# A change to a kernel

A Trainium2 kernel in raw Bass. Each change is traced through the code before it is run; then its result is given, and at the end why.

## The inputs

From the reference program:

~~~python
D_MODEL = 1024
BATCH = 1
SEQ = 256
DEPTH = 4
N_MIXERS = 3
FOX_HEADS = 16
FOX_HEAD_DIM = D_MODEL // FOX_HEADS
Q_BLOCK = 128
S5_GROUP = 16
S5_GROUPS = D_MODEL // S5_GROUP
S5_STATE = 64
SCAN_CHUNK = 128
POOL_WINDOWS = (2, 4, 8, 16)
POOL_GROUP = D_MODEL // len(POOL_WINDOWS)
D_FF = ((8 * D_MODEL + 3 * 256 - 1) // (3 * 256)) * 256
DN_ALPHA = (2.0 * DEPTH) ** 0.25
DN_BETA = (8.0 * DEPTH) ** -0.25
LN_EPS = 1e-5
N_FOX = (DEPTH + 2) // 3
N_S5 = (DEPTH + 1) // 3
N_POOL = DEPTH // 3
kernel_name = "fox_s5_pool_interleaved_deepnorm"
_drawn_inputs = setup_inputs
def setup_inputs(seed: int = 0) -> dict:
    key = jax.random.key(seed)
    ks = jax.random.split(key, 32)
    f32 = jnp.float32
    def nrm(k, shape, sc):
        return jax.random.normal(k, shape, f32) * sc
    d = D_MODEL
    a_im_base = math.pi * jnp.arange(S5_STATE, dtype=f32)
    return {
        "x": nrm(ks[0], (BATCH, SEQ, d), 1.0),
        "ln_g": 1.0 + nrm(ks[1], (DEPTH, 2, d), 0.02),
        "ln_b": nrm(ks[2], (DEPTH, 2, d), 0.02),
        "fox_w_qkv": nrm(ks[3], (N_FOX, d, 3 * d), d ** -0.5),
        "fox_w_f": nrm(ks[4], (N_FOX, d, FOX_HEADS), 0.1 * d ** -0.5),
        "fox_b_f": jax.random.uniform(ks[5], (N_FOX, FOX_HEADS), f32, 1.0, 6.0),
        "fox_w_o": nrm(ks[6], (N_FOX, d, d), DN_BETA * d ** -0.5),
        "s5_w_in": nrm(ks[7], (N_S5, d, d), d ** -0.5),
        "s5_a_re": -0.5 + nrm(ks[8], (N_S5, S5_GROUPS, S5_STATE), 0.01),
        "s5_a_im": a_im_base + nrm(ks[9], (N_S5, S5_GROUPS, S5_STATE), 0.01),
        "s5_log_dt": jax.random.uniform(ks[10], (N_S5, S5_GROUPS), f32, math.log(1e-3), math.log(1e-1)),
        "s5_b_re": nrm(ks[11], (N_S5, S5_GROUPS, S5_STATE, S5_GROUP), (2 * S5_GROUP) ** -0.5),
        "s5_b_im": nrm(ks[12], (N_S5, S5_GROUPS, S5_STATE, S5_GROUP), (2 * S5_GROUP) ** -0.5),
        "s5_c_re": nrm(ks[13], (N_S5, S5_GROUPS, S5_GROUP, S5_STATE), S5_STATE ** -0.5),
        "s5_c_im": nrm(ks[14], (N_S5, S5_GROUPS, S5_GROUP, S5_STATE), S5_STATE ** -0.5),
        "s5_d": nrm(ks[15], (N_S5, d), 1.0),
        "s5_w_glu": nrm(ks[16], (N_S5, d, 2 * d), DN_BETA * d ** -0.5),
        "s5_b_glu": nrm(ks[17], (N_S5, 2 * d), 0.02),
        "pool_w_in": nrm(ks[18], (N_POOL, d, d), d ** -0.5),
        "pool_w_grp": nrm(ks[19], (N_POOL, len(POOL_WINDOWS), POOL_GROUP, POOL_GROUP), POOL_GROUP ** -0.5),
        "pool_scale": 1.0 + nrm(ks[20], (N_POOL, d), 0.02),
        "pool_w_out": nrm(ks[21], (N_POOL, d, d), DN_BETA * d ** -0.5),
        "ffn_w1": nrm(ks[22], (DEPTH, d, D_FF), d ** -0.5),
        "ffn_w3": nrm(ks[23], (DEPTH, d, D_FF), d ** -0.5),
        "ffn_w2": nrm(ks[24], (DEPTH, D_FF, d), DN_BETA * D_FF ** -0.5),
    }
def setup_inputs(seed=0):
    import zlib
    import numpy as np
    out = dict(_drawn_inputs(seed))
    spreads = {}
    factors = {'fox_w_f': 37.087,
     's5_a_re': 64.0,
     's5_a_im': 64.0,
     's5_log_dt': 64.0,
     's5_b_re': 64.0,
     's5_b_im': 64.0,
     's5_c_re': 64.0,
     's5_c_im': 64.0,
     's5_b_glu': 28.294,
     'pool_scale': 76.324}
    for name, (base, spread) in spreads.items():
        noise = np.random.default_rng([zlib.crc32(name.encode()), seed]).standard_normal(out[name].shape)
        drawn = base * np.exp(spread * noise) if base else spread * noise
        out[name] = __import__('jax').numpy.asarray(drawn.astype(out[name].dtype))
    for name, factor in factors.items():
        out[name] = (out[name] * factor).astype(out[name].dtype)
    return out
~~~

## The kernel

This version passes the check below. Parts that the changes do not touch are left out, as marked.

~~~python
from contextlib import ExitStack
import numpy as np
import concourse.bass as bass
from concourse import mybir
F32 = mybir.dt.float32
F32R = mybir.dt.float32r
I32 = mybir.dt.int32
ALU = mybir.AluOpType
ACT = mybir.ActivationFunctionType
AX_X = mybir.AxisListType.X
P = 128
SEQ = 256
D = 1024
KC = D // P
TM = SEQ // P
HALF = 512
# ... lines 17 to 29 left out
SPL = 4
EXT = 4
# ... lines 32 to 54 left out
def constants():
# ... lines 56 to 66 left out
    for w, win in enumerate(WINDOWS):
        c[:, C_INV + 16 * w:C_INV + 16 * w + 16] = 1.0 / np.minimum(np.arange(1, 17), win)
    return c
def build(nc, t, layers=DEPTH, last_ffn=True):
# ... lines 71 to 80 left out
    def ring():
        first, more = list(range(SPL)), list(range(SPL, SPL + EXT))
        order = first + more[:2]
        place, before, held = [], [], {}
        for c in range(n_tiles):
            if c == QA_OUT:
                order = order[:2] + more[2:] + order[2:]
            if c == CT_LEFT:
                order = [p for p in order if p in first]
            if c == G0:
                order = first
# ... lines 92 to 104 left out
    place, before = ring()
    with ExitStack() as ctx:
# ... lines 107 to 113 left out
        bank = [ctx.enter_context(nc.psum_tensor(f"bank{i}", [P, HALF], F32)) for i in range(8)]
# ... lines 115 to 118 left out
        x_tm = sb("x_tm", [P, TM, D])
        with ExitStack() as inner:
            xboth = inner.enter_context(nc.sbuf_tensor("xboth", [P, KC, 2, SEQ], F32R))
        xhi, xlo = xboth[:, :, 0, :], xboth[:, :, 1, :]
        toepA = sb("toepA", [P, GROUPS // 2, P])
        swapped_n, = overlay(("swapped_n", [P, HALF], F32))
# ... lines 125 to 131 left out
        turn_sb = sb("turn_sb", [P, 2, HALF])
        stats = sb("stats", [P, 2, 6])
        mv = sb("mv", [P, TM, 2])
        std = sb("std", [P, TM, 1])
        rstd = sb("rstd", [P, TM, 1])
# ... lines 137 to 160 left out
        ka, vt, sc, pT, ones, wf_hi, wf_lo = overlay(
            ("ka", [KQ, HEADS, SEQ], F32), ("vt", [P, TM, D], F32),
# ... lines 163 to 171 left out
        one_row = xhi[:, 2, 0:P]
# ... lines 173 to 179 left out
        h_tm = [slot[0][:, m * SEQ:(m + 1) * SEQ] for m in range(TM)]
        def hi_of(c):
            p = place[c]
            return whi[:, p, :] if p < SPL else ext_hi[:, p - SPL, :] if p < SPL + EXT else far_hi[:, :]
        def lo_of(c):
            p = place[c]
            return wlo[:, p, :] if p < SPL else ext_lo[:, p - SPL, :] if p < SPL + EXT else far_lo[:, :]
        def wide_count(l, c):
            return (l - 1) * (FCH - 2) + c - 1
        def up_at(c):
            return 2 * c if c < 3 else 3 * c - 1 if c < FCH - 2 else 2 * c + FCH - 4
        def down_at(c):
            return 6 + c if c < 2 else 3 * c + 4 if c < FCH - 4 else T_FFN - FCH + c
        def acc_banks(kind):
            return [bank[4], bank[5], bank[2], bank[3]] if kind == "fox" else bank[0:4]
        def toep_of(g):
            return toepA[:, g, :] if g < GROUPS // 2 else BT[:, g - GROUPS // 4, :]
        def after_fox(n):
            return n >= 0 and n % 2 == 0 and MIXERS[n // 2] == "fox"
        def xn_at(n, m, b):
            banks = [bank[6], bank[7], bank[0], bank[1]] if after_fox(n) else bank[4:8]
# ... lines 201 to 206 stand in the diff
        raw_landed = [sem(f"raw_landed{i}") for i in range(RAW)]
        w_hi, w_lo, w_used = sem("w_hi"), sem("w_lo"), sem("w_used")
        small_landed, cst_landed, prm_landed, id_landed = sem("small_landed"), sem("cst_landed"), sem("prm_landed"), sem("id_landed")
        qa0_rows = sem("qa0_rows")
        wfhi_sb, wflo_sb, gate_c, mag_ready = sem("wfhi_sb"), sem("wflo_sb"), sem("gate_c"), sem("mag_ready")
        later_landed, x_landed, bglu_landed = sem("later_landed"), [sem("x0_landed"), sem("x1_landed")], sem("bglu_landed")
        ones_set, bhi_sb, blo_sb = sem("ones_set"), sem("bhi_sb"), sem("blo_sb")
        up1_lo, up3_lo, up1_sum = sem("up1_lo"), sem("up3_lo"), sem("up1_sum")
        sub_done, zeros_set = sem("sub_done"), sem("zeros_set")
        var_ready, std_ready = sem("var_ready"), sem("std_ready")
        xn_ready = [sem("xn0_ready"), sem("xn1_ready")]
        up_ps, hT_ps = sem("up_ps"), sem("hT_ps")
        xnT_ready, xhi_ready, xT_ready = sem("xnT_ready"), sem("xhi_ready"), sem("xT_ready")
        gb_landed = sem("gb_landed")
        silu_ready = sem("silu_ready")
# ... lines 222 to 249 left out
        u_tm = slot[0][:, :].rearrange("p (m d) -> p m d", m=TM)
# ... lines 251 to 269 left out
        pool_m = [slot[3][:, i * HALF:(i + 1) * HALF].rearrange("p (h c) -> p h c", h=2) for i in range(2)]
        pool_order = [6, 7, 4, 5, 2, 3, 0, 1]
        FIRST = [(wf[:, :, :, :], t["wf"]), (bf[:, :], t["bf"])]
        LATER = {0: [(dcol[:, :], t["s5_dcol"]), (pscale[:, :], t["pool_scale"])]}
        for i, (where, name) in enumerate(((1, "s5_B"), (1, "s5_B"), (3, "s5_C"), (3, "s5_C"))):
            part = slice(i % 2 * D, (i % 2 + 1) * D)
            LATER[2 * i + 1] = [(slot[where][:, part], t[name][:, part])]
        N_LATER = sum(len(v) for v in LATER.values())
        ctx.enter_context(nc.allow_low_precision(reason="float32r halves of float32 values"))
        block = ctx.enter_context(nc.Block())
        def toep_block(s, j, h):
            toep = t["toep"].rearrange("p (g n) -> p g n", g=GROUPS)
            return (toep[s * GC:(s + 1) * GC, 16 * j + 8 * h:16 * j + 8 * h + 8, s * GC:P], Msb[h][32 * j:32 * j + GC, :, 0:P - s * GC])
        @block.sync
        def _(sp):
            sp.dma_start(cst[:, 0:P], t["consts"][:, 0:P]).then_inc(id_landed, 16)
# ... lines 286 to 291 stand in the diff
                        sp.dma_start(dst, src).then_inc(small_landed, 16)
            def toep_load(j):
                dst = toepA[:, 16 * j:16 * j + 16, :] if j < 2 else BT[:, 16 * (j - 1):16 * (j - 1) + 16, :]
                sp.dma_start(dst, t["toep"][:, j * 2 * D:(j + 1) * 2 * D].rearrange("p (g n) -> p g n", g=16)).then_inc(tp_ld[j], 16)
            def u_moves(h):
                sp.wait_ge(u1_sb, h + 1)
                for j in (2 * h, 2 * h + 1):
                    sp.dma_start(U2[32 * j + 16:32 * j + 32, :, :], u_tm[:, 1, 256 * j:256 * j + 256]).then_inc(u2_ld[h], 16)
            def toep_moves(T0):
                sp.wait_ge(m_st, 16 * 40)
                sp.wait_ge(m_st_sp, 16 * 24)
                sp.wait_ge(w_used, T0 + KC)
                toep_load(0)
                toep_load(1)
                for j in (2, 3):
                    sp.wait_ge(by_n_ps, j)
                    toep_load(j)
                sp.wait_ge(by_n_ps, 4)
                for r in range(4):
                    at = r // 2 * D + r % 2 * HALF
                    sp.dma_start(bglu[32 * r:32 * r + 1, :], t["b_glu"][:, at:at + HALF]).then_inc(bglu_landed, 16)
# ... lines 313 to 327 left out
            for c in range(RAW, n_tiles):
                sp.wait_ge(w_lo, c - RAW + 1)
                for dst, src in LATER.get(c - KC - RAW, []):
                    sp.dma_start(dst, src).then_inc(later_landed, 16)
                if T1 <= c < T1 + KC:
                    h, k = (c - T1) // 4, T1 + 2 * ((c - T1) % 4)
                    sp.dma_start(raw[:, c % RAW, :].rearrange("p (k d) -> p k d", k=2),
                                 t["w"][k:k + 2, :, h * HALF:(h + 1) * HALF].rearrange("k p d -> p k d")).then_inc(raw_landed[c % RAW], 16)
                else:
                    sp.dma_start(raw[:, c % RAW, :], t["w"][tile_at(c)]).then_inc(raw_landed[c % RAW], 16)
                if c == T1 + RAW + 1:
                    sp.wait_ge(m_d, 1)
                    for s in range(5, STEP):
                        for j in range(4):
                            for h in range(2):
                                sp.dma_start(*toep_block(s, j, h)).then_inc(m_st_sp, 16)
# ... lines 344 to 348 left out
            sp.wait_ge(out_ready[1], 1)
            sp.dma_start(t["out"][P:SEQ, 0:HALF], x_tm[:, 1, 0:HALF]).then_inc(stored, 16)
        @block.gpsimd
        def _(pool):
# ... lines 353 to 403 left out
            def s5_turns():
# ... lines 405 to 411 left out
                for k in (1, 2, 4, 8, 16):
                    if 2 * k == NBLK:
                        pool.wait_ge(w_used, F0 + up_at(FCH - 4))
                    n_g = min(GROUPS, HALF // k)
                    for g0 in range(0, GROUPS, n_g):
                        gs = slice(g0, g0 + n_g)
                        bc = lambda v: v[:, gs].unsqueeze(2).to_broadcast([P, n_g, k])
                        e1, e2 = (slot[0][:, i * HALF:i * HALF + n_g * k].rearrange("p (g n) -> p g n", g=n_g) for i in range(2))
# ... lines 420 to 455 left out
        def _(act):
# ... lines 457 to 460 left out
                ins.then_inc(act_own, 1)
                act.wait_ge(act_own, own[0])
            def hi(c):
                act.wait_ge(raw_landed[c % RAW], 16 * (c // RAW + 1))
                if before[c] is not None:
                    act.wait_ge(w_used, before[c] + 1)
                if c in (QA_OUT + 2, QA_OUT + 3):
                    act.wait_ge(s_ps, HEADS)
                if c == FAR:
                    act.wait_ge(tables, 1)
                if CT_IN <= c < CT_IN + EXT:
                    act.wait_ge(y_ps, 4)
                nc.scalar.activation(hi_of(c), raw[:, c % RAW, :], ACT.Copy).then_inc(w_hi, 1)
            def hi_to(c):
                while nxt[0] <= min(c, n_tiles - 1):
# ... lines 476 to 492 stand in the diff
                if n == n_ln - 1:
                    deviation(n, 1)
                    return
                if last_gate is not None:
                    nc.scalar.preload_act_table(ACT.Sigmoid)
                    last_gate()
                    nc.scalar.preload_act_table(ACT.Sqrt)
                for b in range(4):
                    high(n, 0, b)
                hi_to(ahead)
                deviation(n, 1)
                if table is not None:
                    nc.scalar.preload_act_table(table)
                for b in range(4):
                    high(n, 1, b)
            def ffn(l, n):
# ... lines 509 to 512 left out
                def split_to(c):
                    hi_to(min(c, top))
# ... lines 515 to 517 left out
                def h_half(m):
                    act.wait_ge(hT_ps, TM * l + m + 1)
                    nc.scalar.activation(hhi[:, :, m * P:(m + 1) * P], bank[6 + m][:, 0:SEQ].rearrange("p (c t) -> p c t", c=2), ACT.Copy).then_inc(hhi_ready, 1)
                def wide_silu(c, used1, between):
                    act.wait_ge(w_used, used1)
                    nc.scalar.copy(up_part[0], bank[4][:, SEQ:HALF]).then_inc(up1_lo, 1)
# ... lines 524 to 527 left out
                    nc.scalar.copy(up_part[1], bank[5][:, SEQ:HALF]).then_inc(up3_lo, 1)
# ... lines 529 to 570 left out
            def fox(l, f):
# ... lines 572 to 575 left out
                for c in range(KC):
                    hi_to(T0 + c + 2 + (AHEAD if l > 0 else 0))
# ... lines 578 to 581 left out
                    if l == 0 and c in (3, 4, 6, 7):
                        i = (3, 4, 6, 7).index(c)
# ... lines 584 to 593 left out
                for j in range(2):
                    act.wait_ge(w_used, T0 + KC)
                    nc.scalar.copy(vt[:, 0, j * HALF:(j + 1) * HALF], bank[j][:, :]).then_inc(v_sb, 1)
                E1 = PAIRS * f
                E2 = HEADS * f
                for j in range(PAIRS + 2):
                    tq = T0 + KC + 2 * j
                    more = ahead_at(l, j)
                    if j == PAIRS:
                        hi_to(tq + 3 + more)
                    if j < PAIRS:
                        hi_to(tq + 2 + more)
# ... lines 606 to 608 left out
                        hi_to(tq + 3 + more)
# ... lines 610 to 625 left out
                for c in range(KC - 1):
                    hi_to(min(T0 + KC + 2 * PAIRS + c + 2 + ahead_at(l, PAIRS + c), T0 + T_FOX + AHEAD - 1))
            def s5(l, n):
                T0 = starts[l]
                def u_out(h):
                    act.wait_ge(u_ps, h + 1)
                    nc.scalar.copy(u_tm[:, 0, h * HALF:(h + 1) * HALF], bank[2 * h][:, :]).then_inc(u0_sb, 1)
# ... lines 633 to 642 left out
                def states_by_n(j):
                    act.wait_ge(by_n_ps, j + 1)
                    nc.scalar.copy(u_tm[:, j % 2, j // 2 * HALF:(j // 2 + 1) * HALF], bank[4 + j][:, :]).then_inc(by_n_sb, 1)
# ... lines 646 to 657 left out
                hi_to(T0 + 5)
                u_out(0)
                hi_to(T0 + 8)
# ... lines 661 to 666 left out
                hi_to(T0 + 9)
# ... lines 668 to 673 left out
                hi_to(T0 + 10)
# ... lines 675 to 678 left out
                hi_to(T0 + KC + 5)
# ... lines 680 to 689 left out
                def gated(j, m):
                    nc.scalar.activation(slot[1][:, (2 * j + m) * HALF:(2 * j + m + 1) * HALF], bank[4 - 4 * j + 2 * m + 1][:, :], ACT.Sigmoid).then_inc(sig_sb, 1)
                for j in range(2):
                    for c in range(KC):
                        hi_to(min(T0 + KC + j * KC + c + 2 + j * min(c, AHEAD), T0 + T_S5 + AHEAD - 1))
                    for m in range(TM):
# ... lines 696 to 708 left out
            def poolmix(l):
# ... lines 710 to 716 left out
                def z_high(k):
# ... lines 718 to 722 left out
                    nc.scalar.activation(xhi[:, q, :], bank[4 + k % 4][:, 0:SEQ], ACT.Copy, scale=pscale[:, q:q + 1]).then_inc(zhi_sb, 1)
                for i in range(KC):
                    p = i // 2
                    hi_to(T0 + i + 3 + AHEAD)
                    act.wait_ge(w_used, T0 + i + 1)
                    if i >= 4:
                        act.wait_ge(pm_sb, p - 1)
                    nc.scalar.copy(pool_u[p % 2][:, i % 2, PADT:], bank[i % 2][:, 0:SEQ]).then_inc(pu_sb, 1)
                    if i % 2 == 1 and p >= 1:
                        p_high(p - 1)
                for k in range(4):
                    z_high(k)
                hi_to(T0 + KC + 3 + AHEAD)
                p_high(KC // 2 - 1)
                hi_to(T0 + KC + 4 + AHEAD)
                for k in range(4, KC):
                    z_high(k)
# ... lines 740 to 746 stand in the diff
            f = 0
            for l in range(layers):
                kind = MIXERS[l]
                last_gate = None
                if kind == "fox":
                    fox(l, f)
                    f += 1
                elif kind == "s5":
                    last_gate = s5(l, n)
                else:
                    poolmix(l)
                end = starts[l] + MIX_TILES[kind]
                ln(n, end + AHEAD, ACT.Silu, last_gate)
                ffn(l, n)
# ... lines 761 to 764 left out
            act.dma_start(t["out"][0:P, :], x_tm[:, 0, :]).then_inc(stored, 16)
            act.wait_ge(out_ready[1], 2)
            act.dma_start(t["out"][P:SEQ, HALF:D], x_tm[:, 1, HALF:D]).then_inc(stored, 16)
            act.wait_ge(stored, 16 * 3)
        @block.vector
        def _(dve):
# ... lines 771 to 779 left out
                ins.then_inc(dve_own, 1)
            def marked():
                dve.wait_ge(dve_own, own[0])
            def lo(c):
                dve.wait_ge(w_hi, c + 1)
                V.tensor_tensor(lo_of(c), raw[:, c % RAW, :], hi_of(c).bitcast(F32), ALU.subtract).then_inc(w_lo, 1)
            def lo_to(c):
                while nxt[0] <= min(c, n_tiles - 1):
                    lo(nxt[0])
                    nxt[0] += 1
            def residual(n, m, j, src):
                if n > 0:
                    dve.wait_ge(xn_ready[m], 2 * n)
                cols = slice(j * HALF, (j + 1) * HALF)
                step(V.scalar_tensor_tensor(x_tm[:, m, cols], x_tm[:, m, cols], ALPHA, src, ALU.mult, ALU.add))
# ... lines 795 to 811 stand in the diff
                        if j == 1:
                            residual(n, m, j, glu(m, j))
                        return
                    b = 2 * m + j
                    if b < 3:
                        dve.wait_ge(sub_done, 3 * n + b + 1)
                    else:
                        dve.wait_ge(w_used, last_tile + 1)
                    residual(n, m, j, acc_banks(MIXERS[n // 2] if n % 2 == 0 else None)[b][:, :])
                def aggregate(m):
                    marked()
                    V.bn_aggr(mv[:, m, :], stats[:, :, :]).then_inc(var_ready, 1)
                def centred(m, j):
                    dve.wait_ge(var_ready, 2 * n + m + 1)
                    cols = slice(j * HALF, (j + 1) * HALF)
                    mark(V.scalar_tensor_tensor(x_tm[:, m, cols], x_tm[:, m, cols], mv[:, m, 0:1], gb[:, 0, cols], ALU.subtract, ALU.mult))
                def inverse(m):
                    dve.wait_ge(std_ready, TM * n + m + 1)
                    mark(V.reciprocal(rstd[:, m, :], std[:, m, :]))
                def shifted(m, j):
                    marked()
                    cols = slice(j * HALF, (j + 1) * HALF)
                    done = out_ready[m] if n == n_ln - 1 else xn_ready[m]
                    V.scalar_tensor_tensor(x_tm[:, m, cols], x_tm[:, m, cols], rstd[:, m, :], gb[:, 1, cols], ALU.mult, ALU.add).then_inc(done, 1)
# ... lines 836 to 848 left out
                if between:
                    low(n, 0, 0)
                summed(1, 0)
                measure(1, 0)
                if between:
                    low(n, 0, 1)
# ... lines 855 to 857 left out
                if between:
                    low(n, 0, 2)
# ... lines 860 to 862 left out
                if between:
                    low(n, 0, 3)
                centred(1, 1)
                shifted(1, 1)
                if between:
                    for b in range(4):
                        low(n, 1, b)
                    lo_to(ahead)
            def ffn(l, n):
# ... lines 872 to 877 left out
                def split_to(c):
                    lo_to(min(c, top))
# ... lines 880 to 935 left out
            def fox(l, f):
# ... lines 937 to 942 left out
                for c in range(KC):
                    lo_to(T0 + c + 2 + (AHEAD if l > 0 else 0))
# ... lines 945 to 959 left out
                for j in range(2):
                    V.tensor_copy(vt[:, 1, j * HALF:(j + 1) * HALF], bank[2 + j][:, :]).then_inc(v_sb, 1)
                for j in range(PAIRS + 2):
                    tq = T0 + KC + 2 * j
                    more = ahead_at(l, j)
                    if j < PAIRS:
                        lo_to(tq + 2 + more)
# ... lines 967 to 972 left out
                    if j == PAIRS:
                        lo_to(tq + 3 + more)
                    if j < PAIRS:
# ... lines 976 to 978 left out
                        lo_to(tq + 3 + more)
# ... lines 980 to 996 left out
                for c in range(KC - 1):
                    lo_to(min(T0 + KC + 2 * PAIRS + c + 2 + ahead_at(l, PAIRS + c), T0 + T_FOX + AHEAD - 1))
# ... lines 999 to 1127 left out
            def s5(l, n):
                T0 = starts[l]
                G = GROUPS
                def u_out(h):
                    dve.wait_ge(w_used, T0 + 4 * h + 4)
                    V.tensor_copy(u_tm[:, 1, h * HALF:(h + 1) * HALF], bank[2 * h + 1][:, :]).then_inc(u1_sb, 1)
# ... lines 1134 to 1137 left out
                def turned(j):
                    q = slice(16 * j, 16 * j + 16)
                    c = slice(HALF * j, HALF * (j + 1))
# ... lines 1141 to 1164 left out
                lo_to(T0 + 5)
                u_out(0)
                lo_to(T0 + 8)
# ... lines 1168 to 1180 left out
                lo_to(T0 + 9)
# ... lines 1182 to 1186 left out
                lo_to(T0 + KC + 4)
                lo_to(T0 + KC + 5)
# ... lines 1189 to 1192 left out
                def glu(m, j):
# ... lines 1194 to 1199 left out
                    q = slice((2 * j + m) * HALF, (2 * j + m + 1) * HALF)
                    step(V.tensor_tensor(slot[3][:, q], bank[4 - 4 * j + 2 * m][:, :], slot[1][:, q], ALU.mult))
                    return slot[3][:, q]
                for j in range(2):
                    for c in range(KC):
                        lo_to(min(T0 + KC + j * KC + c + 2 + j * min(c, AHEAD), T0 + T_S5 + AHEAD - 1))
                    for m in range(TM):
# ... lines 1207 to 1209 left out
            def poolmix(l):
# ... lines 1211 to 1238 left out
                def z_low(k):
                    q = pool_order[k]
                    dve.wait_ge(zhi_sb, k + 1)
                    V.scalar_tensor_tensor(xlo[:, q, :], bank[4 + k % 4][:, 0:SEQ], pscale[:, q:q + 1], xhi[:, q, :].bitcast(F32), ALU.mult, ALU.subtract).then_inc(zlo_sb, 1)
                lo_to(T0 + 4 + AHEAD)
                sums_of(0)
                lo_to(T0 + 6 + AHEAD)
                sums_of(1)
                p_low(0)
                lo_to(T0 + 8 + AHEAD)
                sums_of(2)
                p_low(1)
                lo_to(T0 + 9 + AHEAD)
                z_low(0)
                z_low(1)
                lo_to(T0 + 10 + AHEAD)
                sums_of(3)
                p_low(2)
                lo_to(T0 + 11 + AHEAD)
# ... lines 1258 to 1260 left out
                lo_to(T0 + 12 + AHEAD)
                for k in range(4, KC):
                    z_low(k)
                for c in range(KC + 2, KC + 2 + KC - 1):
                    lo_to(min(T0 + c + 2 + AHEAD, T0 + T_POOL + AHEAD - 1))
# ... lines 1266 to 1277 left out
                    f += 1
                elif kind == "s5":
                    glu = s5(l, n)
                else:
                    poolmix(l)
                end = starts[l] + MIX_TILES[kind]
                ln(n, end - 1, end + AHEAD, glu)
                ffn(l, n)
                ln(n + 1, end + T_FFN - 1, end + T_FFN + (2 if l == 0 else AHEAD))
                n += 2
        @block.tensor
        def _(pe):
            mm = nc.tensor.matmul
            def turn_x(n, m, pairs):
                for b in pairs:
# ... lines 1293 to 1298 stand in the diff
                        if m == 1:
                            pe.wait_ge(xT_ready, nth(n, 0, b))
                    for q in range(2):
                        ins = nc.tensor.transpose(xn_at(n, m, b)[:, q * P:(q + 1) * P], x_tm[:, m, (2 * b + q) * P:(2 * b + q + 1) * P], ident)
                    ins.then_inc(xnT_ready, 1)
            def fm(c, dst, bhi, blo, chunks=None, w_at=None, n=None):
                chunks = list(range(KC)) if chunks is None else chunks
                w_at = (lambda i: slice(i * P, (i + 1) * P)) if w_at is None else w_at
                if n is not None:
                    for b in range(KC // 2):
                        pe.wait_ge(xhi_ready, nth(n, 1, b))
                        for kc in (2 * b, 2 * b + 1):
                            mm(dst, hi_of(c)[:, w_at(kc)], bhi[:, kc, :], start=(kc == 0), stop=False)
                            mm(dst, lo_of(c)[:, w_at(kc)], bhi[:, kc, :], start=False, stop=False)
                        pe.wait_ge(xT_ready, nth(n, 1, b))
                        for kc in (2 * b, 2 * b + 1):
                            ins = mm(dst, hi_of(c)[:, w_at(kc)], blo[:, kc, :], start=False, stop=(kc == KC - 1))
                    return ins
                for i, kc in enumerate(chunks):
                    wh, wl = hi_of(c)[:, w_at(i)], lo_of(c)[:, w_at(i)]
                    mm(dst, wh, bhi[:, kc, :], start=(i == 0), stop=False)
                    mm(dst, wh, blo[:, kc, :], start=False, stop=False)
                    ins = mm(dst, wl, bhi[:, kc, :], start=False, stop=(i == len(chunks) - 1))
                return ins
            def fm_wide(c, dst):
                def both(kc):
                    return mm(dst[:, :], hi_of(c)[:, kc * P:(kc + 1) * P], xboth[:, kc, :, :].rearrange("p a t -> p (a t)"), start=kc == 0, stop=kc == KC - 1)
                def low(kc):
                    return mm(dst[:, 0:SEQ], lo_of(c)[:, kc * P:(kc + 1) * P], xhi[:, kc, :], start=False, stop=False)
                both(0)
                low(0)
                for kc in range(1, KC):
                    low(kc)
                    ins = both(kc)
                return ins
            def tm_half(c, m, a_hi, a_lo, banks, first, last=False, lo_ready=None):
                cols = slice(m * P, (m + 1) * P)
                for j in range(2):
                    mm(banks[2 * m + j][:, :], a_hi[:, cols], hi_of(c)[:, j * HALF:(j + 1) * HALF], start=first, stop=False)
                for j in range(2):
                    mm(banks[2 * m + j][:, :], a_hi[:, cols], lo_of(c)[:, j * HALF:(j + 1) * HALF], start=False, stop=False)
                if lo_ready is not None:
                    pe.wait_ge(xT_ready, lo_ready)
                for j in range(2):
                    ins = mm(banks[2 * m + j][:, :], a_lo[:, cols], hi_of(c)[:, j * HALF:(j + 1) * HALF], start=False, stop=last)
                return ins
            def tm(c, a_hi, a_lo, banks, first, last, done=None):
                for m in range(TM):
                    ins = tm_half(c, m, a_hi, a_lo, banks, first, last)
                    if done is not None:
# ... lines 1349 to 1366 stand in the diff
                    cols, half = slice(b // 2 * P, (b // 2 + 1) * P), slice((b + swap) % 2 * HALF, ((b + swap) % 2 + 1) * HALF)
                    return mm(banks[b][:, :], (a_lo if lo_act else a_hi)[:, cols], (lo_of if lo_w else hi_of)(c)[:, half], start=False, stop=stop)
                def all3(i, b):
                    product(i, b, False, False)
                    product(i, b, False, True)
                    return product(i, b, True, False, i == LAST - 1)
                for i in range(LAST - 1):
                    ready(i)
                    all3(i, 0)
                if late:
                    for i in range(LAST - 1):
                        all3(i, 1)
                    ready(LAST - 1)
                    all3(LAST - 1, 0).then_inc(sub_done, 1)
                else:
# ... lines 1382 to 1391 left out
                if n < n_ln - 1:
                    turn_x(n, 0, (0, 1))
# ... lines 1394 to 1396 left out
            def idle_products(b, cols, times=1):
                for _ in range(times):
                    mm(bank[b][:, 0:cols], ident, cst[:, 0:cols], start=True, stop=True)
            def zero_products(b, times):
                for _ in range(times):
                    mm(bank[b][:, 0:SEQ], turn_sb[:, 0, 0:P], turn_sb[:, 0, 0:SEQ], start=True, stop=True)
            def ffn(l, n):
# ... lines 1404 to 1406 left out
                def up_both(m):
# ... lines 1408 to 1410 left out
                    def product(kc, x, w, start=False, stop=False):
                        return mm(out, x[:, kc, m * P:(m + 1) * P], w[:, 0:4, kc * P:(kc + 1) * P], start=start, stop=stop)
                    def high(b):
                        pe.wait_ge(xhi_ready, nth(n, m, b))
                        for kc in (2 * b, 2 * b + 1):
                            product(kc, xhi, w[0], kc == 0)
                            product(kc, xhi, w[1])
                    def low(b):
                        pe.wait_ge(xT_ready, nth(n, m, b))
                        for kc in (2 * b, 2 * b + 1):
                            ins = product(kc, xlo, w[0], False, kc == KC - 1)
                        return ins
                    high(0)
                    if m == 0:
                        turn_x(n, 0, (2, 3))
                    high(1)
                    if m == 1:
                        turn_x(n, 1, (2, 3))
                    low(0)
                    high(2)
                    low(1)
                    high(3)
                    low(2)
                    if m == 0:
                        turn_x(n, 1, (0, 1))
                    return low(3)
# ... lines 1437 to 1441 left out
                def up1(c):
# ... lines 1443 to 1446 left out
                    used(fm_wide(u, bank[4]) if l > 0 else fm(u, bank[4][:, 0:SEQ], xhi, xlo))
                def up3(c):
# ... lines 1449 to 1451 left out
                    used(fm_wide(u, bank[5]) if l > 0 else fm(u, bank[5][:, 0:SEQ], xhi, xlo))
# ... lines 1453 to 1466 left out
                def m_half(h):
# ... lines 1468 to 1471 left out
                    for i in range(2):
                        b = 2 * h + i
                        for q in range(4):
                            for j in range(4):
                                g = 16 * j + 4 * b + q
                                lhs = slot[1][:, g * GC:g * GC + 32]
                                mm(bank[6 + i][32 * j:32 * j + 32, q * P:q * P + GC], lhs, CA[:, g, :], start=True, stop=True)
                                ins = mm(bank[6 + i][32 * j:32 * j + 32, q * P + GC:(q + 1) * P], lhs,
# ... lines 1480 to 1504 left out
                    pe.wait_ge(hlo_ready, E0 + h + i + 1)
                tm_end(n + 1, [(t + i,) + h_buf(h + i) for i in range(3)], ready)
            def fox(l, f, n):
                T0 = starts[l]
                E1, E2 = PAIRS * f, HEADS * f
                def gate_logits():
                    pe.wait_ge(xT_ready, 8 * (n + 1) + 8 if n >= 0 else 8)
                    pe.wait_ge(wflo_sb, f + 1)
                    for kc in range(KC):
                        mm(bank[4][0:HEADS, 0:SEQ], wf_hi[:, kc, :], xhi[:, kc, :], start=(kc == 0), stop=False)
                        mm(bank[4][0:HEADS, 0:SEQ], wf_hi[:, kc, :], xlo[:, kc, :], start=False, stop=False)
                        ins = mm(bank[4][0:HEADS, 0:SEQ], wf_lo[:, kc, :], xhi[:, kc, :], start=False, stop=(kc == KC - 1))
                    ins.then_inc(gate_ps, 1)
                if n < 0:
# ... lines 1519 to 1525 stand in the diff
                else:
                    for m in range(TM):
                        for c in range(4):
                            pe.wait_ge(w_lo, T0 + c + 1)
                            pe.wait_ge(xhi_ready, nth(n, m, c // 2))
                            ins = tm_half(T0 + c, m, xhi[:, c, :], xlo[:, c, :], bank[0:4], c == 0, False, nth(n, m, c // 2))
                            if m == 1:
                                used(ins)
                            if c == 0:
                                turn_x(n, m, (2, 3))
                        if m == 0:
                            turn_x(n, 1, (0, 1))
                    gate_logits()
                    for c in range(4, KC):
                        pe.wait_ge(w_lo, T0 + c + 1)
                        used(tm(T0 + c, xhi[:, c, :], xlo[:, c, :], bank[0:4], False, c == KC - 1))
# ... lines 1542 to 1544 left out
                for j in range(PAIRS + 2):
                    tq = T0 + KC + 2 * j
                    if j < PAIRS:
# ... lines 1548 to 1550 left out
                        ins = fm(tq, bank[4][:, 0:SEQ], xhi, xlo)
# ... lines 1552 to 1555 left out
                        ins = fm(tq + 1, bank[5][:, 0:SEQ], xhi, xlo)
# ... lines 1557 to 1576 left out
                    if 1 <= j <= PAIRS:
# ... lines 1578 to 1585 left out
                        for s in range(2):
# ... lines 1587 to 1589 left out
                            mm(bank[6 + s][:, 0:P], qa_of(f)[:, h, 0:P], ka[:, h, 0:P], start=True, stop=True)
                            mm(bank[6 + s][:, P:3 * P], qa_of(f)[:, h, P:SEQ], ka[:, h, :], start=True, stop=True).then_inc(s_ps, 1)
                    if j >= 2:
# ... lines 1593 to 1595 left out
                        for s in range(2):
# ... lines 1597 to 1599 left out
                            mm(o[dst, 0:SEQ], vt[:, 0, h * HD:(h + 1) * HD], pT[:, s, 0:SEQ], start=True, stop=False)
                            ins = mm(o[dst, P:SEQ], vt[:, 1, h * HD:(h + 1) * HD], pT[:, s, SEQ:3 * P], start=False, stop=True)
# ... lines 1602 to 1610 left out
            def s5(l, n):
                T0 = starts[l]
                def u_half(i, m, ready=False):
# ... lines 1614 to 1616 left out
                    if ready:
                        pe.wait_ge(xhi_ready, nth(n, m, i))
                    for k, kc in enumerate(kcs):
                        half = slice(k * HALF, (k + 1) * HALF)
                        mm(dst, xhi[:, kc, cols], hi_of(t)[:, half], start=(kc == 0), stop=False)
                        mm(dst, xhi[:, kc, cols], lo_of(t)[:, half], start=False, stop=False)
                    if ready:
                        pe.wait_ge(xT_ready, nth(n, m, i))
                    for k, kc in enumerate(kcs):
                        half = slice(k * HALF, (k + 1) * HALF)
                        ins = mm(dst, xlo[:, kc, cols], hi_of(t)[:, half], start=False, stop=(kc == KC - 1))
# ... lines 1628 to 1641 left out
                def states_by_n(j):
                    pe.wait_ge(uT_sb, j + 1)
                    for q in range(4):
                        for i in range(4):
                            g = 16 * j + 4 * q + i
                            ins = mm(bank[4 + j][32 * i:32 * i + 32, q * P:(q + 1) * P], Ust[:, g, :], BT[:, g, :],
                                     start=True, stop=True, tile_position=(0, 32 * i), skip_group_check=True)
                    ins.then_inc(by_n_ps, 1)
                def states(j):
# ... lines 1651 to 1655 left out
                    for q in range(4):
                        at = j // 2 * HALF + q * P
# ... lines 1658 to 1664 left out
                def swapped_back(j):
                    pe.wait_ge(g_sb, j + 1)
                    mm(back_bank[j][:, :], perm, slot[3][:, j * HALF:(j + 1) * HALF], start=True, stop=True).then_inc(gw_ps, 1)
                def y_at(h, e, q):
                    return [(32 * h + 8 * p + 4 * e + q, ybank[2 * h + e][32 * p:32 * p + 32, q * P:(q + 1) * P], (0, 32 * p)) for p in range(4)]
                def within(h):
                    for j in (2 * h, 2 * h + 1):
                        pe.wait_ge(tp_ld[j], 16)
                    for e in range(2):
                        for q in range(4):
                            for g, dst, pos in y_at(h, e, q):
                                mm(dst, Ust[:, g, :], toep_of(g), start=(q == 0), stop=False, tile_position=pos, skip_group_check=True)
                def across(h):
                    pe.wait_ge(hs_sb, 2 * h + 2)
                    for e in range(2):
                        for q in range(4):
                            for g, dst, pos in y_at(h, e, q):
                                ins = mm(dst, Hs[:, g, :], CT[:, g, :, :].rearrange("p d c -> p (d c)"),
# ... lines 1683 to 1694 left out
                def bias(j, first):
                    for b in range(4):
                        r = slice(32 * (2 * (b % 2) + j), 32 * (2 * (b % 2) + j) + 1)
                        mm(bank[4 - 4 * j + b][:, :], one_row[r, :], bhi[r, :], start=first, stop=False)
                        mm(bank[4 - 4 * j + b][:, :], one_row[r, :], blo[r, :], start=False, stop=False)
# ... lines 1700 to 1706 left out
                for m in range(TM):
                    for i in range(2):
# ... lines 1709 to 1712 left out
                        if i == 0:
                            turn_x(n, m, (2, 3))
                    if m == 0:
                        turn_x(n, 1, (0, 1))
# ... lines 1717 to 1772 left out
            def poolmix(l, n):
                T0 = starts[l]
                turn_x(n, 0, (2, 3))
                idle_products(1, 384, 4)
                turn_x(n, 1, (0, 1))
                turn_x(n, 1, (2, 3))
                for i in range(KC):
# ... lines 1780 to 1782 left out
                    used(fm(T0 + i, bank[i % 2][:, 0:SEQ], xhi, xlo, n=n if i == 0 else None))
# ... lines 1784 to 1794 left out
                def outer(at, k):
                    q = pool_order[k]
                    pe.wait_ge(zlo_sb, k + 1)
                    pe.wait_ge(w_lo, T0 + at + 1)
                    used(tm(T0 + at, xhi[:, q, :], xlo[:, q, :], bank[0:4], k == 0, False))
                pe.wait_ge(w_lo, T0 + KC + 1)
                group(KC, 3, 0)
                group(KC, 2, 2)
                pe.wait_ge(pu_sb, KC)
                outer(KC + 1, 0)
                outer(KC + 2, 1)
                pe.wait_ge(w_lo, T0 + KC + 4)
                group(KC + 3, 1, 4)
                group(KC + 3, 0, 6)
                T2 = T0 + KC + 2
                for k in range(2, KC - 3):
                    outer(KC + 2 + k, k)
                pe.wait_ge(zlo_sb, KC)
# ... lines 1813 to 1823 stand in the diff
            for l in range(layers):
                kind = MIXERS[l]
                if kind == "fox":
                    fox(l, f, n)
                    f += 1
                elif kind == "s5":
                    s5(l, n)
                else:
                    poolmix(l, n)
                ffn(l, n + 1)
                n += 2
def _pack(w):
    tiles = []
    def fm(a, c):
        tiles.append(a[:, c * P:(c + 1) * P].reshape(KC, P, P).transpose(1, 0, 2).reshape(P, D))
# ... lines 1839 to 1841 left out
    for l, kind in enumerate(MIXERS):
# ... lines 1843 to 1853 left out
        elif kind == "s5":
            for kc in range(KC):
                tm(w["s5_w_in"][i], kc)
            for j in range(2):
                for kc in range(KC):
                    rows = w["s5_w_glu"][i][kc * P:(kc + 1) * P]
                    tiles.append(np.concatenate([rows[:, j * HALF:(j + 1) * HALF], rows[:, D + j * HALF:D + (j + 1) * HALF]], 1))
# ... lines 1861 to 1916 left out
~~~

## The check

Each version is built for the chip and then run in the instruction-level simulator with its race detector on. The run must end, and the outputs must be finite and agree with the reference within bounds. A version can fail by a data race, a semaphore race, a deadlock, NaN or inf, wrong values, a read of memory that it has not written, or a refusal by the build. The simulator fills memory that was never written with NaN and refuses most reads of bytes that still belong to an earlier tile. The race detector takes semaphore waits and drains, with what follows from them, as order. Queue order serves between TensorE's matmuls and transposes, except in the row-tile case below; on another engine it does not order a compute instruction's write after an earlier compute instruction's read, whatever the distance. It also counts as data races, when nothing orders them, two engines on one PSUM bank and 32-partition quadrant, reads included; two matmuls from different row tiles of one tiling mode into one bank and quadrant; and two Pool instructions in which different Q7 cores both read or both write the same 16 partitions, the cores being counted from each operand's start partition. A wait on an engine's compute instruction covers its earlier compute instructions. Most reads of SBUF or PSUM bytes last written under another tensor's name are refused, padding included.

## Change 1, to the kernel above

~~~diff
--- before.py
+++ after.py
@@ -201,6 +201,9 @@
             return banks[b][:, m * SEQ:(m + 1) * SEQ]
         def up_half(n, m):
             return bank[4 + m] if after_fox(n) else bank[m]
+        opening_order = [(0, 0), (0, 1), (0, 2), (0, 3), (1, 0), (1, 1), (1, 2), (1, 3)]
+        def opened(m, b):
+            return opening_order.index((m, b)) + 1
         def nth(n, m, b):
             return 8 * (n + 1) + 4 * m + b + 1
         gb = slot[2][:, :].rearrange("p (k d) -> p k d", k=2)
@@ -286,6 +289,8 @@
             sp.dma_start(x_tm[:, 0, :], t["x"][0:P, :]).then_inc(x_landed[0], 16)
             for c in range(RAW):
                 sp.dma_start(raw[:, c, :], t["w"][c]).then_inc(raw_landed[c], 16)
+                if c == 0:
+                    sp.dma_start(x_tm[:, 1, :], t["x"][P:SEQ, :]).then_inc(x_landed[1], 16)
                 if c == 1:
                     sp.dma_start(cst[:, P:], t["consts"][:, P:]).then_inc(cst_landed, 16)
                     for dst, src in FIRST:
@@ -476,17 +481,17 @@
                     hi(nxt[0])
                     nxt[0] += 1
             def high(n, m, b):
-                act.wait_ge(xnT_ready, nth(n, m if n >= 0 else 1, b))
+                act.wait_ge(xnT_ready, nth(n, m, b))
                 nc.scalar.activation(xhi[:, 2 * b:2 * b + 2, m * P:(m + 1) * P],
                                      xn_at(n, m, b).rearrange("p (k t) -> p k t", k=2), ACT.Copy).then_inc(xhi_ready, 1)
             def deviation(n, m):
                 act.wait_ge(var_ready, 2 * n + m + 1)
                 nc.scalar.activation(std[:, m, :], mv[:, m, 1:2], ACT.Sqrt, bias=cst[:, C_EPS:C_EPS + 1]).then_inc(std_ready, 1)
             def opening():
-                for b in range(4):
-                    for m in range(TM):
-                        high(-1, m, b)
-                    hi_to(min(b, 2))
+                for i, (m, b) in enumerate(opening_order):
+                    high(-1, m, b)
+                    if i in (1, 5, 7):
+                        hi_to((1, 5, 7).index(i))
             def ln(n, ahead, table, last_gate=None):
                 nc.scalar.preload_act_table(ACT.Sqrt)
                 deviation(n, 0)
@@ -740,7 +745,6 @@
                 for c in range(KC + 2, KC + 2 + KC - 1):
                     hi_to(min(T0 + c + 2 + AHEAD, T0 + T_POOL + AHEAD - 1))
             act.dma_start(prm[:, :, :], t["s5_prm"]).then_inc(prm_landed, 16)
-            act.dma_start(x_tm[:, 1, :], t["x"][P:SEQ, :]).then_inc(x_landed[1], 16)
             nc.scalar.preload_act_table(ACT.Exp)
             opening()
             n = 0
@@ -795,17 +799,15 @@
             def measure(m, j):
                 mark(V.bn_stats(stats[:, j, :], x_tm[:, m, j * HALF:(j + 1) * HALF]))
             def low(n, m, b):
-                dve.wait_ge(xhi_ready, nth(n, m, b) if n >= 0 else 2 * b + 2)
+                dve.wait_ge(xhi_ready, nth(n, m, b) if n >= 0 else opened(m, b))
                 pair, cols = slice(2 * b, 2 * b + 2), slice(m * P, (m + 1) * P)
                 V.tensor_tensor(xlo[:, pair, cols], xn_at(n, m, b).rearrange("p (k t) -> p k t", k=2),
                                 xhi[:, pair, cols].bitcast(F32), ALU.subtract).then_inc(xT_ready, 1)
             def opening():
-                lo_to(0)
-                for b in range(4):
-                    for m in range(TM):
-                        low(-1, m, b)
-                    if b in (1, 2):
-                        lo_to(b)
+                for i, (m, b) in enumerate(opening_order):
+                    low(-1, m, b)
+                    if i in (1, 5, 7):
+                        lo_to((1, 5, 7).index(i))
             def ln(n, last_tile, ahead, glu=None):
                 def summed(m, j):
                     if glu is not None:
@@ -1293,6 +1295,8 @@
                     if n < 0:
                         if b == 0:
                             pe.wait_ge(x_landed[m], 16)
+                        if m == 1:
+                            pe.wait_ge(xT_ready, opened(0, b))
                     else:
                         if b % 2 == 0:
                             pe.wait_ge(xn_ready[m], 2 * n + b // 2 + 1)
@@ -1349,18 +1353,24 @@
                         done(m, ins)
                 return ins
             def tm_first(c, banks):
-                def products(a, w, first=False):
-                    for m in range(TM):
-                        for j in range(2):
-                            ins = mm(banks[2 * m + j][:, :], a[:, 0, m * P:(m + 1) * P], w[:, j * HALF:(j + 1) * HALF], start=first, stop=False)
+                def products(m, a, w, first=False):
+                    for j in range(2):
+                        ins = mm(banks[2 * m + j][:, :], a[:, 0, m * P:(m + 1) * P], w[:, j * HALF:(j + 1) * HALF], start=first, stop=False)
                     return ins
                 pe.wait_ge(w_hi, c + 1)
-                pe.wait_ge(xhi_ready, 2)
-                products(xhi, hi_of(c), True)
+                pe.wait_ge(xhi_ready, opened(0, 0))
+                products(0, xhi, hi_of(c), True)
+                turn_x(-1, 1, (0, 1))
                 pe.wait_ge(w_lo, c + 1)
-                products(xhi, lo_of(c))
-                pe.wait_ge(xT_ready, 2)
-                return products(xlo, hi_of(c))
+                products(0, xhi, lo_of(c))
+                pe.wait_ge(xT_ready, opened(0, 0))
+                products(0, xlo, hi_of(c))
+                turn_x(-1, 1, (2, 3))
+                pe.wait_ge(xhi_ready, opened(1, 0))
+                products(1, xhi, hi_of(c), True)
+                products(1, xhi, lo_of(c))
+                pe.wait_ge(xT_ready, opened(1, 0))
+                return products(1, xlo, hi_of(c))
             def tm_end(n, acts, ready, banks=bank[0:4], swap=0, late=False):
                 def product(i, b, lo_act, lo_w, stop=False):
                     c, a_hi, a_lo = acts[i]
@@ -1519,7 +1529,7 @@
                     used(tm_first(T0, bank[0:4]))
                     for c in range(1, KC):
                         pe.wait_ge(w_lo, T0 + c + 1)
-                        pe.wait_ge(xT_ready, 2 * (c // 2) + 2)
+                        pe.wait_ge(xT_ready, opened(1, c // 2))
                         used(tm(T0 + c, xhi[:, c, :], xlo[:, c, :], bank[0:4], False, c == KC - 1))
                         if c == 1:
                             gate_logits()
@@ -1813,11 +1823,9 @@
                 tm_end(n + 1, [(T2 + k, xhi[:, pool_order[k], :], xlo[:, pool_order[k], :]) for k in (KC - 3, KC - 2, KC - 1)],
                        lambda i: pe.wait_ge(w_lo, T2 + KC - 3 + i + 1))
             pe.wait_ge(zeros_set, 1)
-            zero_products(7, 6)
+            zero_products(7, 4)
             pe.wait_ge(id_landed, 16)
             turn_x(-1, 0, range(4))
-            zero_products(1, 2)
-            turn_x(-1, 1, range(4))
             zero_products(1, 3)
             n = -1
             f = 0
~~~

### Trace

1. Hunks in order.
 - Adds `opening_order` (m-major) and `opened(m, b)`, its index plus 1.
 - SP: `x_tm[:, 1, :]` load after the `c == 0` weight load, on `x_landed[1]`.
 - ACT `high`: waits `xnT_ready` at `nth(n, m, b)` also for n = -1. `opening` walks the new order, with `hi_to` at i = 1, 5, 7.
 - ACT: the old `x_tm[:, 1, :]` load is removed.
 - DVE `low`: waits `xhi_ready >= opened(m, b)`; `opening` walks the same order, with `lo_to` at i = 1, 5, 7.
 - PE `turn_x`: for n < 0, m = 1, waits `xT_ready >= opened(0, b)`.
 - PE `tm_first`: split by m, with the m = 1 transposes placed inside (banks 0-3 and 4-7).
 - PE `fox`: wait becomes `opened(1, c // 2)`.
 - PE prologue: fewer zero products, and `turn_x(-1, 1, range(4))` removed.

2. Numbering. `opened(0, b)` = 1..4 and `opened(1, b)` = 5..8. `nth(-1, m, b)` = 0 + 4m + b + 1, the same numbers. PE increments `xnT_ready` once per (m, b): `turn_x(-1, 0, range(4))` gives 1-4, `(0, 1)` for m = 1 gives 5 and 6, `(2, 3)` gives 7 and 8. ACT increments `xhi_ready` and DVE `xT_ready` in `opening_order`, so all three semaphores agree at every trip, each with one incrementing engine. Totals at the end are 8, 8, 8 as before, so the later `nth(n, ...)` values from 9 upward still hold.

3. Is the load of the second half of x waited for? `turn_x(-1, 1, (0, 1))` reaches b = 0 and waits `x_landed[1] >= 16`. The call with `(2, 3)` has no such wait, but the PE has already stood at the earlier one. There is one DMA on that semaphore, so 16 means all of it landed. SP issues it without any wait on compute. The removed ACT load was the only other writer in the printed lines, and the DMA destination has no earlier reader.

4. PSUM sharing is the serious question. `after_fox(-1)` is false, so `xn_at(-1, m, b)` is `bank[4 + b]`, columns m·256 to m·256+255: both m values share a bank and all four quadrants. The m = 1 transposes now come while ACT and DVE are busy with m = 0. Can PE write bank 4 while either reads it?
 - m = 1, b = 0: PE waits `xT_ready >= 1`, which is `low(-1, 0, 0)` complete. That instruction waited `xhi_ready >= 1`, which is `high(-1, 0, 0)` complete. Both readers of bank 4 have finished.
 - b = 1: `xT_ready >= 2`, bank 5 free in the same way.
 - b = 3: `xT_ready >= 4`, bank 7 free.
 The wait sits inside the `for b` loop, before the transposes of that b, so each bank gets its own.

5. The other direction: `high(-1, 1, 0)` waits `xnT_ready >= 5`, so the PE has finished bank 4; `low(-1, 1, 0)` waits `xhi_ready >= 5`. ACT and DVE therefore never meet in one bank: for each (m, b), DVE follows ACT, and ACT's m = 1 read follows PE, which followed DVE's m = 0 read. For m = 0, `high(-1, 0, b)` waits b + 1, while PE may be on bank 4 + b + 1, another bank. A transpose for m = 1 may clear bits of the whole bank; the Trainium skill's PSUM page says only the bits are cleared, not the data, and the m = 0 half has been consumed anyway.

6. `tm_first`, c = 0. m = 0 uses banks 0 and 1, m = 1 banks 2 and 3. Each bank gets one product with `start=True` first, then two with `start=False`; `first` defaults to False for the others. Operands of m = 0: `hi_of(0)` under `w_hi >= 1`, xhi under `xhi_ready >= 1`, `lo_of(0)` under `w_lo >= 1`, xlo under `xT_ready >= 1`. Operands of m = 1: xhi under `xhi_ready >= 5`, xlo under `xT_ready >= 5`; the weight halves were awaited earlier in the same queue. Transposes between touch banks 4-7 only, so no open group is cleared. The returned last product gives a single `used` increment, which follows both m parts.

7. Can the four engines wait in a ring?
 - Past its `zeros_set` wait, PE issues the four m = 0 turns with no dependence on ACT or DVE.
 - ACT: `high` (0,0), (0,1), `hi(0)`, then (0,2), (0,3). All need only xnT 1-4 and `raw_landed[0]`.
 - DVE: `low` (0,0), (0,1), `lo(0)` (needs w_hi 1, issued by ACT), then (0,2), (0,3).
 - PE then passes w_hi 1, xhi 1, xT 1 and 2, w_lo 1, xT 3 and 4. Each of these is produced before ACT or DVE first needs m = 1.
 - ACT (1,0), (1,1) need xnT 5 and 6, issued by then; after them `hi(1)`; (1,2), (1,3) need 7 and 8, issued before PE waits xhi 5; then `hi(2)`.
 - DVE follows: (1,0), (1,1), `lo(1)`, (1,2), (1,3), `lo(2)`.
 - PE at c = 1 waits w_lo 2 and xT 5, both reachable.
 No ring appears.

8. `hi_to` and `lo_to` totals: `(1, 5, 7).index(i)` yields 0, 1, 2, so both openings end after tile 2, where the old ones ended. SP's loop for c >= RAW waits `w_lo` counts, whose order is unchanged.

9. The `fox` loop: c = 1 waits xT 5 and reads chunk 1 of pair 0, both m. c = 2, 3 wait 6 (pair 1); c = 7 waits 8 (pair 3). Since `low(1, b)` follows `low(0, b)` on DVE, and each follows its `high`, both halves of xhi and xlo are covered.

10. `gate_logits` after c = 1 reads every chunk and writes bank 4; it waits `xT_ready >= 8`. DVE reaches 8 without help from later PE work, as step 7 shows, and all readers of banks 4-7 are then done. The producer of `wflo_sb` is left out; the printed diff alters nothing in it.

11. Zero products: bank 7 gets 4 before the transposes, bank 1 gets 3 before `tm_first` opens bank 1 with `start=True`. Nothing reads those results, both writers are PE with full-height operands, and `zeros_set` still precedes them. The order of sums per output element is not altered in a way that matters.

12. `turn_x` with n >= 0 takes the unchanged else branch, so layers after the opening keep their waits. The names `opened` and `opening_order` are defined in `build`, ahead of the engine blocks; no operand or space is new.

13. Weighing: the riskiest new access is the m = 1 transpose into a bank half-read by ACT and DVE, and it is closed by `pe.wait_ge(xT_ready, opened(0, b))` together with DVE's own wait on `xhi_ready`. The counts agree and no ring of waits was found. The forecast is that this version passes.

Verdict before the run: it passes the check (chance of passing: 93 in 100).

### Result

The version passed the check. It also gave the right result on a Trainium2 chip.

## Why change 1 passed

A near version failed with a data race:

~~~text
PsumBankConflict: PSUM bank conflict (core 0): PE WRITE(bank4) and the earlier DVE READ(bank4) both use PSUM bank 4, partitions 0-31, and nothing orders them: the earlier instruction is DVE instruction #17 and engine PE is only synchronized with DVE instructions through #1.
Prior Instruction I-3550 : DVE TensorTensor wait:S[xhi_ready]>=1 out=[dt.float32r@xboth_set+256:[[4096, 128], [512, 2], [1, 128]]] in=[dt.float32@bank4_set:[[512, 128], [1, 256]], dt.float32@xboth_set:[[4096, 128], [512, 2], [1, 128]]] op=AluOpType.subtract  update:S[xT_ready]++1
[cut]
~~~

From that version to this one:

~~~diff
--- before.py
+++ after.py
@@ -202,5 +202,5 @@
         def up_half(n, m):
             return bank[4 + m] if after_fox(n) else bank[m]
-        opening_order = [(0, 0), (0, 1), (0, 2), (1, 0), (1, 1), (0, 3), (1, 2), (1, 3)]
+        opening_order = [(0, 0), (0, 1), (0, 2), (0, 3), (1, 0), (1, 1), (1, 2), (1, 3)]
         def opened(m, b):
             return opening_order.index((m, b)) + 1
@@ -491,6 +491,6 @@
                 for i, (m, b) in enumerate(opening_order):
                     high(-1, m, b)
-                    if i in (1, 4, 7):
-                        hi_to(i // 3)
+                    if i in (1, 5, 7):
+                        hi_to((1, 5, 7).index(i))
             def ln(n, ahead, table, last_gate=None):
                 nc.scalar.preload_act_table(ACT.Sqrt)
@@ -807,6 +807,6 @@
                 for i, (m, b) in enumerate(opening_order):
                     low(-1, m, b)
-                    if i in (1, 4, 7):
-                        lo_to(i // 3)
+                    if i in (1, 5, 7):
+                        lo_to((1, 5, 7).index(i))
             def ln(n, last_tile, ahead, glu=None):
                 def summed(m, j):
@@ -1296,4 +1296,6 @@
                         if b == 0:
                             pe.wait_ge(x_landed[m], 16)
+                        if m == 1:
+                            pe.wait_ge(xT_ready, opened(0, b))
                     else:
                         if b % 2 == 0:
@@ -1359,9 +1361,10 @@
                 pe.wait_ge(xhi_ready, opened(0, 0))
                 products(0, xhi, hi_of(c), True)
-                turn_x(-1, 1, range(4))
+                turn_x(-1, 1, (0, 1))
                 pe.wait_ge(w_lo, c + 1)
                 products(0, xhi, lo_of(c))
                 pe.wait_ge(xT_ready, opened(0, 0))
                 products(0, xlo, hi_of(c))
+                turn_x(-1, 1, (2, 3))
                 pe.wait_ge(xhi_ready, opened(1, 0))
                 products(1, xhi, hi_of(c), True)
~~~

The risk is reuse of PSUM banks. For n = -1, `xn_at` gives `bank[4 + b]` for both m, so the m = 1 transposes write banks that ACT's `high` and DVE's `low` read for m = 0.

In the kernel before the change ACT waited `nth(n, m if n >= 0 else 1, b)`, so no reader touched a bank before both transposes into it had finished. The change lets ACT start after the m = 0 transpose, and that protection goes.

Its replacement is `pe.wait_ge(xT_ready, opened(0, b))`, which stands before each m = 1 transpose pair. `low(-1, 0, b)` raises `xT_ready` to b + 1 and itself waited `xhi_ready` for ACT's read, so one wait covers both readers.

The near version lacked that line. At its first m = 1 transpose PE had waited `xhi_ready` at 1, which covers ACT's read of bank 4 but not DVE's. The message names that pair: PE's write of bank 4 and I-3550, the subtract waiting `xhi_ready` >= 1, with PE synchronized with DVE only through #1.

That two engines on one bank and quadrant conflict, reads included, comes from the check, the message and the PSUM page.

No ring arises: PE has issued every transpose that `xT_ready` 1 to 4 depends on before it waits for them.

The trace in hindsight. Step 4 decided it, with step 5 for the opposite direction; the near version's message confirms the hazard step 4 asked about. Step 3 is false in "the only other writer in the printed lines": `residual`, `centred` and `shifted` also write `x_tm[:, m, cols]`, m = 1 included, though later. Step 7's "with no dependence on ACT or DVE" sets aside the `zeros_set` wait, so the absence of a ring there rested on left-out lines, since the producer of `zeros_set` is not printed. So did its claim that ACT's work up to (0, 3), `hi(0)` included, needs only xnT 1-4 and `raw_landed[0]`, because `before` and several tile constants are not printed, and step 10's `wflo_sb`. The result settles these doubts: no deadlock, and right values on the chip too.

To carry over. When a change lets readers start on one half of a PSUM bank before the other half is written, check that the later TensorE write waits for the last of the readers on every engine, not just for the first.
